# A change to a kernel

A Trainium2 kernel in raw Bass. Each change is traced through the code before it is run; then its result is given, and at the end why.

## The inputs

From the reference program:

~~~python
D_MODEL = 1024
BATCH = 1
SEQ = 512
DEPTH = 1
DEC_BATCH = 1
DEC_SEQ = 32
PAST_LEN = 256
CHUNK = 64
EPS = 1e-6
NEG = -1e30
N_HEADS_A = 16
N_KV_A = 4
GROUP_A = N_HEADS_A // N_KV_A
HEAD_DIM_A = D_MODEL // N_HEADS_A
WINDOW = 128
WIN_CHUNKS = WINDOW // CHUNK
BAND = (WIN_CHUNKS + 1) * CHUNK
N_HEADS_B = 4
DV_B = D_MODEL // N_HEADS_B
DK_B = DV_B // 2
GATE_RANK = 16
GATE_TAU = 16.0
GLA_BLOCK = 16
D_FF = (((8 * D_MODEL + 2) // 3 + 255) // 256) * 256
WA_Q = N_HEADS_A * HEAD_DIM_A
WA_KV = N_KV_A * HEAD_DIM_A
WB_K = N_HEADS_B * DK_B
WB_V = N_HEADS_B * DV_B
SPLIT_SIZES = (WA_Q, WA_KV, WA_KV, WB_K, WB_K, WB_V, WB_V, GATE_RANK, D_MODEL, D_MODEL)
SPLIT_POINTS = tuple(int(v) for v in np.cumsum(SPLIT_SIZES)[:-1])
P_IN = int(sum(SPLIT_SIZES))
kernel_name = "hybrid_swa_sink_gla_stream_step"
_drawn_inputs = setup_inputs
def setup_inputs(seed: int = 0) -> dict:
    key = jax.random.key(seed)
    ks = jax.random.split(key, 20)
    nrm = lambda k, shape, s: jax.random.normal(k, shape, jnp.float32) * s
    L = min(WINDOW, PAST_LEN)
    return {
        "x_prompt": nrm(ks[0], (BATCH, SEQ, D_MODEL), 1.0),
        "x_sample": nrm(ks[1], (DEC_BATCH, DEC_SEQ, D_MODEL), 1.0),
        "cache_swa_k": nrm(ks[2], (DEPTH, DEC_BATCH, L, N_KV_A, HEAD_DIM_A), 1.0),
        "cache_swa_v": nrm(ks[3], (DEPTH, DEC_BATCH, L, N_KV_A, HEAD_DIM_A), 1.0),
        "state_gla": nrm(ks[4], (DEPTH, DEC_BATCH, N_HEADS_B, DK_B, DV_B), 0.5),
        "w_in": nrm(ks[5], (DEPTH, D_MODEL, P_IN), D_MODEL ** -0.5),
        "w_a2": nrm(ks[6], (DEPTH, GATE_RANK, WB_K), GATE_RANK ** -0.5),
        "b_a": nrm(ks[7], (DEPTH, WB_K), 0.1),
        "g_q": 1.0 + nrm(ks[8], (DEPTH, HEAD_DIM_A), 0.02),
        "g_k": 1.0 + nrm(ks[9], (DEPTH, HEAD_DIM_A), 0.02),
        "sinks": nrm(ks[10], (DEPTH, N_HEADS_A), 0.5),
        "g_ob": 1.0 + nrm(ks[11], (DEPTH, DV_B), 0.02),
        "w_out": nrm(ks[12], (DEPTH, D_MODEL, D_MODEL), D_MODEL ** -0.5),
        "g_mix": 1.0 + nrm(ks[13], (DEPTH, D_MODEL), 0.02),
        "g_ffn": 1.0 + nrm(ks[14], (DEPTH, D_MODEL), 0.02),
        "w_gate": nrm(ks[15], (DEPTH, D_MODEL, D_FF), D_MODEL ** -0.5),
        "w_up": nrm(ks[16], (DEPTH, D_MODEL, D_FF), D_MODEL ** -0.5),
        "w_down": nrm(ks[17], (DEPTH, D_FF, D_MODEL), D_FF ** -0.5),
    }
def setup_inputs(seed=0):
    import zlib
    import numpy as np
    out = dict(_drawn_inputs(seed))
    spreads = {}
    factors = {'g_q': 40.533, 'sinks': 200.0, 'g_ob': 8.0, 'g_ffn': 4.048}
    for name, (base, spread) in spreads.items():
        noise = np.random.default_rng([zlib.crc32(name.encode()), seed]).standard_normal(out[name].shape)
        drawn = base * np.exp(spread * noise) if base else spread * noise
        out[name] = __import__('jax').numpy.asarray(drawn.astype(out[name].dtype))
    for name, factor in factors.items():
        out[name] = (out[name] * factor).astype(out[name].dtype)
    return out
~~~

## The kernel

This version passes the check below. Parts that the changes do not touch are left out, as marked.

~~~python
from contextlib import ExitStack
import numpy as np
import concourse.bass as bass
from concourse import mybir
F32 = mybir.dt.float32
F32R = mybir.dt.float32r
ALU = mybir.AluOpType
ACT = mybir.ActivationFunctionType
P = 128
D = 1024
SEQ = 512
DEC = 32
T = SEQ + DEC
TH = T // 2
KC = D // P
# ... lines 16 to 19 left out
HEADS_B, DK, DV = 4, 128, 256
# ... lines 21 to 25 left out
RING = 4
LN_EXP, EXP_TANH = "natural_log_exp_and_others", "exp_and_others"
TOK = [(j * P, P) for j in range(SEQ // P)] + [(SEQ, DEC)]
NJ = len(TOK)
SJ = NJ - 1
# ... lines 31 to 45 left out
IN_TILES = input_tiles()
N_IN = len(IN_TILES)
TILE_OF = {(kind, i): n for n, (kind, i, _) in enumerate(IN_TILES)}
OUT0 = N_IN
FF_GROUPS = [8, 8, 6]
GU0, DN0 = [], []
_n = OUT0 + KC
for _m in FF_GROUPS:
    GU0.append(_n)
    DN0.append(_n + 2 * _m)
    _n += 2 * _m + KC
N_TILES = _n
# ... lines 58 to 64 stand in the diff
NU = len(UNITS)
# ... lines 66 to 72 stand in the diff
def gla_tile(h, step):
    return 7 + 4 * h + (0, 1, 1, 2)[step]
# ... lines 75 to 77 left out
GLA_FINISH = [n + (2 if h == HEADS_B - 1 else 1) for h, n in enumerate(GLA_INPUTS)]
# ... lines 79 to 85 left out
NORMS = norm_order()
def unit_shape(u):
    g, j, par = UNITS[u]
    heads = (4 * g + par, 4 * g + 2 + par)
    lo = P if j == 0 else 0
    hi = P + DEC if j == SJ else 2 * P
    return g, j, par, heads, TOK[j][1], lo, hi
def mixer_program(nc, x_prompt, x_sample, cache_k, cache_v, state, w_in, w_a2, b_a, g_q, g_k, sinks,
                  g_ob, w_out, g_mix, g_ffn, w_gate, w_up, w_down,
                  y_prompt, y_sample, nk_p, nv_p, ns_p, nk_s, nv_s, ns_s):
    with ExitStack() as ctx:
        def sem(name):
            return ctx.enter_context(nc.semaphore(name))
        def tensor(where, name, shape, dt=F32):
            return where.enter_context(nc.sbuf_tensor(name, shape, dt))
        h_hi = tensor(ctx, "h_hi", [P, KC, T], F32R)
        h_lo = tensor(ctx, "h_lo", [P, KC, T], F32R)
        wraw = tensor(ctx, "wraw", [P, RING, KC, P])
        w_hi = tensor(ctx, "w_hi", [P, RING, KC, P], F32R)
        w_lo = tensor(ctx, "w_lo", [P, RING, KC, P], F32R)
        ident = tensor(ctx, "ident", [P, P])
        ones = tensor(ctx, "ones", [P, P])
        head_ones = tensor(ctx, "head_ones", [P, P])
        param = tensor(ctx, "param", [P, 24])
# ... lines 110 to 113 left out
        sq = tensor(ctx, "sq", [P, 2, T])
        rs = tensor(ctx, "rs", [P, T])
        rt = tensor(ctx, "rt", [P, T])
        rv = tensor(ctx, "rv", [P, T])
        G_MIX, G_FFN, B_A, G_OB, G_Q, G_K = 0, 8, 16, 20, 22, 23
        mix = ExitStack()
# ... lines 120 to 140 left out
        S = tensor(gla, "S", [P, 3, DV])
# ... lines 142 to 165 left out
        es = tensor(att_mem, "es", [P, NB, 2])
        sm = tensor(att_mem, "sm", [P, NB, 2])
# ... lines 168 to 201 stand in the diff
            return ap.rearrange("p (b n) -> p b n", b=2)
        wload = [sem(f"wload{r}") for r in range(RING)]
        w_split = sem("w_split")
        pool_step = sem("pool_step")
        gemm_done = sem("gemm_done")
        set_free = [sem("set_free0"), sem("set_free1")]
        post_done = sem("post_done")
        in_x = [sem(f"in_x{j}") for j in range(NJ)]
        in_small = sem("in_small")
        in_caches = sem("in_caches")
        hi_done = sem("hi_done")
# ... lines 213 to 227 left out
        norm_done = sem("norm_done")
# ... lines 229 to 248 left out
        out_sem = sem("out_sem")
        s_out = [sem("s_out0"), sem("s_out1")]
        qk_done = sem("qk_done")
# ... lines 252 to 254 left out
        pt_done = sem("pt_done")
# ... lines 256 to 259 left out
        gb_used = sem("gb_used")
# ... lines 261 to 263 left out
        xt_done = sem("xt_done")
        xt_ok = sem("xt_ok")
        x2_sq = sem("x2_sq")
        x2_sum = sem("x2_sum")
        x2_ssq = sem("x2_ssq")
# ... lines 269 to 277 stand in the diff
        y_ok = sem("y_ok")
        y_out = [sem("y_out0"), sem("y_out1")]
        block = ctx.enter_context(nc.Block())
        @block.sync
        def _(sp):
            def load_rows(js):
                for j in js:
                    t0, nt = TOK[j]
                    src = x_sample[0] if j == SJ else x_prompt[0, t0:t0 + nt, :]
                    sp.dma_start(xtok[0:nt, j, :], src).then_inc(in_x[j], 16)
# ... lines 288 to 290 left out
            for dst, src in [
# ... lines 292 to 298 left out
                sp.dma_start(dst, src).then_inc(in_small, 16)
            for n, (_kind, _i, runs) in enumerate(IN_TILES):
                if n == 1:
                    sp.wait_ge(in_small, 16 * N_SMALL)
                    sp.wait_ge(in_x[SJ], 16)
                if n >= RING:
                    sp.wait_ge(w_split, n - RING + 1)
                at = 0
                for col, width in runs:
                    src = w_in[0, :, col:col + width].rearrange("(k p) n -> p k n", p=P)
                    sp.dma_start(wraw[:, n % RING, :, at:at + width], src).then_inc(
                        wload[n % RING], 32 // len(runs))
                    at += width
                if n == RING - 1:
                    for dst, src in [(wa2[:, :], w_a2[0]),
                                     (kc_tok[:, :], cache_k[0, 0].rearrange("t h d -> t (h d)")),
# ... lines 315 to 339 stand in the diff
            pool.memset(cmask[:, :], 1.0).then_inc(pool_step, 1)
            pool.wait_ge(pool_step, 2)
            pool.affine_select(out=ident[:, :], in_=ident[:, :], compare_op=ALU.not_equal, fill=1.0,
# ... lines 343 to 349 left out
            pool.affine_select(out=cm, in_=cm, compare_op=ALU.is_ge, fill=0.0, base=0,
                               pattern=[[-32, 4], [0, 32]], channel_multiplier=1).then_inc(const_pool, 1)
# ... lines 352 to 367 stand in the diff
                for b in range(2):
                    cols = slice(b * TH, (b + 1) * TH)
                    o = ps[:, 512 * b:512 * b + TH]
                    pe.matmul(o, w_hi[:, slot, kc, :], b_hi[:, kc, cols], start=(kc == 0), stop=False)
                    pe.matmul(o, w_hi[:, slot, kc, :], b_lo[:, kc, cols], start=False, stop=False)
                    mm = pe.matmul(o, w_lo[:, slot, kc, :], b_hi[:, kc, cols], start=False, stop=(kc == last))
                return mm
# ... lines 375 to 380 left out
            def turn_input(c):
# ... lines 382 to 386 left out
                for j, (t0, nt) in enumerate(TOK):
                    mm = pe.transpose(TURNED[c % 3][:, t0:t0 + nt], xtok[0:nt, j, c * P:(c + 1) * P],
                                      ident[0:nt, 0:nt])
                mm.then_inc(x_turned, 1)
            for c in range(3):
                turn_input(c)
            def gate_logits(h):
                pe.wait_ge(set_free[0], 1)
# ... lines 395 to 537 left out
            for n in range(N_IN):
                pe.wait_ge(w_split, n + 1)
                if n >= 2:
                    pe.wait_ge(set_free[n % 2], uses_before(n))
                for kc in range(KC):
                    if n == 0:
                        if kc == 0:
                            pe.wait_ge(param_ok, 2)
                        pe.wait_ge(h_ok, kc + 1)
                    mm = chunk(n % RING, G[n % 2], kc, KC - 1, h_hi, h_lo)
                    if kc == KC - 1:
                        mm.then_inc(gemm_done, 1)
# ... lines 550 to 563 stand in the diff
                pe.wait_ge(w_split, n + 1)
                pe.wait_ge(set_free[n % 2], uses_before(n))
                for kc in range(KC):
                    if i == 0:
                        pe.wait_ge(m_lo_ok, kc + 1)
                    m_hi, m_lo = (e_hi, e_lo) if kc < EARLY else (h_hi, h_lo)
                    mm = chunk(n % RING, G[n % 2], kc, KC - 1, m_hi, m_lo)
                    if kc == KC - 1:
                        mm.then_inc(gemm_done, 1)
                    if i == 1 and kc == 2:
# ... lines 574 to 576 left out
            def turn_rows(i):
                n = DN0[-1] + i
                pe.wait_ge(set_free[n % 2], uses_before(n) + 1)
                if i >= 2:
                    pe.wait_ge(y_ok, i - 1)
# ... lines 582 to 636 stand in the diff
            def link(ins):
# ... lines 638 to 653 stand in the diff
                nt = TOK[j][1]
                act.wait_ge(in_x[j], 16)
                if k >= 2:
                    act.wait_ge(x_sq, k - 1)
                act.activation((G[1], X[0])[k % 2][0:nt, :], xtok[0:nt, j, :], ACT.Square,
                               accum_out=rv[0:nt, j:j + 1]).then_inc(x_sq, 1)
            act.wait_ge(x_sq, len(ROWS_ACT))
            act.wait_ge(x_sums, len(ROWS_DVE))
            link(act.activation(rs[:, 0:NJ], rv[:, 0:NJ], ACT.Ln, scale=1.0 / D, bias=eps[:, :]))
            act.activation(rt[:, 0:NJ], rs[:, 0:NJ], ACT.Exp, scale=-0.5).then_inc(r_ok, 1)
# ... lines 664 to 671 left out
            for c in range(KC):
# ... lines 673 to 675 left out
                act.activation(h_hi[:, c, :], TURNED[c % 3][:, 0:T], ACT.Copy,
                               scale=param[:, G_MIX + c:G_MIX + c + 1]).then_inc(h_hi_ok, 1)
            high_part(3)
            def gate_logs(h):
# ... lines 680 to 682 left out
                act.activation(h2(tB[:, 0:T]), halves(X[h % 2]), ACT.Abs,
                               bias=param[:, B_A + h:B_A + h + 1]).then_inc(z_abs, 1)
# ... lines 685 to 804 left out
            def slot(u):
# ... lines 806 to 809 left out
            def merged_high_part(i):
                act.wait_ge(m_ok, i + 1)
                dst = e_hi if i < EARLY else h_hi
                act.activation(dst[:, i, :], obT[:, i, :], ACT.Copy).then_inc(m_hi_ok, 1)
            for n in range(N_IN):
# ... lines 815 to 817 left out
                if n >= 1 and IN_TILES[n - 1][0] in ("kA", "qA"):
                    act.wait_ge(set_free[(n - 1) % 2], uses_before(n - 1) + 2)
# ... lines 820 to 833 left out
                if n == TILE_OF["ga", 0]:
                    act.preload_act_table_set(EXP_TANH)
# ... lines 836 to 841 stand in the diff
                    for i in range(EARLY, SOON):
                        merged_high_part(i)
# ... lines 844 to 848 left out
                if n < N_IN - 1:
                    high_part(n + RING)
# ... lines 851 to 859 left out
            high_part(N_IN - 1 + RING)
            act.wait_ge(out_sem, 64)
            for i in range(KC):
                n = OUT0 + i
                act.wait_ge(xt_done, i + 1)
# ... lines 865 to 897 stand in the diff
                    act.wait_ge(y_out[i % 2], 32 * (i // 2))
                link(act.activation(ytok[:, i % 2, 0:4, :], X[i % 2][:, 0:SEQ].rearrange("p (j n) -> p j n", n=P),
                                    ACT.Copy))
                act.activation(ytok[0:DEC, i % 2, SJ, :], X[i % 2][0:DEC, SEQ:SEQ + P], ACT.Copy).then_inc(y_ok, 1)
                act.wait_ge(y_ok, i + 1)
                c = slice(i * P, (i + 1) * P)
# ... lines 904 to 914 stand in the diff
        @block.vector
        def _(dve):
            steps = [0]
            def link(ins):
                steps[0] += 1
                ins.then_inc(dve_step, 1)
                dve.wait_ge(dve_step, steps[0])
            def refine(x, r, t, done=None):
                link(dve.scalar_tensor_tensor(out=t, in0=x, scalar=-0.5, in1=r, op0=ALU.mult, op1=ALU.mult))
# ... lines 924 to 929 left out
            dve.memset(ones[:, :], 1.0).then_inc(const_dve, 1)
            dve.memset(rv[:, 0:NJ], 1.0).then_inc(const_dve, 1)
# ... lines 932 to 939 left out
            for k, j in enumerate(ROWS_DVE):
                dve.wait_ge(in_x[j], 16)
                if k >= 1:
                    dve.wait_ge(x_sums, k)
                dve.tensor_tensor_reduce(X[1][:, :], xtok[:, j, :], xtok[:, j, :], 1.0, 0.0, ALU.mult, ALU.add,
                                         rv[:, j:j + 1]).then_inc(x_sums, 1)
# ... lines 946 to 1166 left out
            def merge(i):
                dve.wait_ge(oa_ok, 2 * NJ * (i // 2 + 1))
                dve.tensor_tensor(obT[:, i, :], obT[:, i, :], gaT[:, i, :], ALU.add).then_inc(m_ok, 1)
            def merged_low_part(i):
                dve.wait_ge(m_hi_ok, i + 1)
                hi, lo = (e_hi, e_lo) if i < EARLY else (h_hi, h_lo)
# ... lines 1173 to 1175 left out
            for n in range(N_IN):
# ... lines 1177 to 1194 left out
                    if n == GLA_FINISH[h]:
                        gla_inputs(h, 1)
# ... lines 1197 to 1202 stand in the diff
                    for i in range(EARLY, SOON):
                        merged_low_part(i)
                gates(n)
                slot(2 * (n - UNIT0) + 1)
# ... lines 1207 to 1217 left out
            def add_squares(c):
                dve.wait_ge(x2_sq, c + 1)
                if c >= 1:
                    dve.wait_ge(x2_sum, c)
# ... lines 1222 to 1231 stand in the diff
                n = OUT0 + i
                dve.wait_ge(gemm_done, n + 1)
                dve.wait_ge(xt_ok, i + 1)
# ... lines 1235 to 1291 stand in the diff
         (1, 1, HEADS_B, DK, DV), (1, 1, DEC, KV_A, HD), (1, 1, DEC, KV_A, HD), (1, 1, HEADS_B, DK, DV)]
def kernel(**inputs):
# ... lines 1294 to 1297 left out
    for name in _INS:
        a = np.ascontiguousarray(inputs[name])
        arrays[f"in_{name}_dram"] = a
        args.append(nc.dram_tensor(f"in_{name}_dram", a.shape, mybir.dt.from_np(a.dtype),
                                   kind="ExternalInput").ap())
    for i, shape in enumerate(_OUTS):
        args.append(nc.dram_tensor(f"out_{i}_dram", shape, F32, kind="ExternalOutput").ap())
# ... lines 1305 to 1307 left out
~~~

## The check

Each version is built for the chip and then run in the instruction-level simulator with its race detector on. The run must end, and the outputs must be finite and agree with the reference within bounds. A version can fail by a data race, a semaphore race, a deadlock, NaN or inf, wrong values, a read of memory that it has not written, or a refusal by the build. The simulator fills memory that was never written with NaN and refuses most reads of bytes that still belong to an earlier tile.

## Change 1, to the kernel above

~~~diff
--- before.py
+++ after.py
@@ -58,7 +58,16 @@
 N_SMALL = 7
 USES = [2 if kind in ("vB", "vA", "kA", "qA") else 1 for kind, _, _ in IN_TILES]
 USES += [1] * (N_TILES - N_IN)
+PAIRS = [(g, GU0[g] + 2 * i) for g, m in enumerate(FF_GROUPS) for i in range(m)]
+FIRST = [sum(FF_GROUPS[:g]) for g in range(len(FF_GROUPS))]
+PAIR_OF = {}
+for _q, (_g, _n) in enumerate(PAIRS):
+    PAIR_OF[_n] = PAIR_OF[_n + 1] = _q
+    USES[_n] = USES[_n + 1] = 0
+HK = KC // 2
 POST_TILES = [n for n in range(N_IN) if USES[n] == 2]
+def gemms(n):
+    return sum(m not in PAIR_OF for m in range(n))
 def uses_before(n):
     return sum(USES[m] for m in range(n % 2, n, 2))
 UNITS = [(g, j, par) for g in range(KV_A) for j in range(NJ) for par in range(2)]
@@ -66,7 +75,7 @@
 NB = 4
 LAG_T, LAG_V = 3, 4
 UNIT0 = TILE_OF["ga", 1]
-EARLY = 3
+EARLY = 2
 SOON = 5
 KEYS_OUT = TILE_OF["qA", 2]
 BIAS0 = TILE_OF["qA", 1]
@@ -168,34 +177,50 @@
         den = tensor(att_mem, "den", [P, NB, 2])
         rd = tensor(att_mem, "rd", [P, NB, 2])
         att_mem.close()
+        rows = ExitStack()
+        tensor(rows, "gap_gaT", [P, 2 * KC, T])
+        xtok = tensor(rows, "xtok", [P, NJ, D])
+        rows.close()
+        mix.close()
+        f_mem = ExitStack()
+        fa_hi = tensor(f_mem, "fa_hi", [P, HK, 2, TH], F32R)
+        fa_lo = tensor(f_mem, "fa_lo", [P, HK, 2, TH], F32R)
         early = ExitStack()
+        tensor(early, "gap_hi", [P, HK - 1, 5, TH])
         e_hi = tensor(early, "e_hi", [P, EARLY, T], F32R)
+        early.close()
+        fb_hi = tensor(f_mem, "fb_hi", [P, HK, 5, TH], F32R)
+        early = ExitStack()
+        tensor(early, "gap_lo", [P, HK - 1, 5, TH])
         e_lo = tensor(early, "e_lo", [P, EARLY, T], F32R)
         early.close()
-        rows = ExitStack()
-        ffn_work = ExitStack()
-        tensor(rows, "gap_gaT", [P, KC, T])
-        x2T = tensor(rows, "x2T", [P, KC, T])
-        xtok = tensor(rows, "xtok", [P, NJ, D])
-        xTi = tensor(rows, "xTi", [P, 2, T])
-        x2g = tensor(rows, "x2g", [P, 2, T])
-        rows.close()
-        tensor(ffn_work, "gap_rows", [P, 2 * KC, T])
-        ft = tensor(ffn_work, "ft", [P, 2, T])
-        fs = tensor(ffn_work, "fs", [P, 2, T])
-        fa = tensor(ffn_work, "fa", [P, 2, T])
-        fg = tensor(ffn_work, "fg", [P, 2, T])
-        ytok = tensor(ffn_work, "ytok", [P, 2, NJ, P])
-        ffn_work.close()
-        mix.close()
-        f_mem = ExitStack()
-        f_hi = tensor(f_mem, "f_hi", [P, KC, T], F32R)
-        f_lo = tensor(f_mem, "f_lo", [P, KC, T], F32R)
+        fb_lo = tensor(f_mem, "fb_lo", [P, HK, 5, TH], F32R)
+        x2T = tensor(f_mem, "x2T", [P, KC, T])
+        c_hi = [tensor(f_mem, "c_hi0", [P, 3, HK, P], F32R)]
+        c_lo = [tensor(f_mem, "c_lo0", [P, 3, HK, P], F32R)]
+        csum = tensor(f_mem, "csum", [P, 3, HK, P])
+        merge_mem = ExitStack()
+        xcol = tensor(merge_mem, "xcol", [P, 2, NJ, P])
+        xTi = tensor(merge_mem, "xTi", [P, 2, T])
+        fin = tensor(merge_mem, "fin", [P, 5, TH])
+        merge_mem.close()
+        c_hi.append(tensor(f_mem, "c_hi1", [P, 3, HK, P], F32R))
+        c_lo.append(tensor(f_mem, "c_lo1", [P, 3, HK, P], F32R))
+        up = tensor(f_mem, "up", [P, T])
+        u2 = tensor(f_mem, "u2", [P, TH])
+        u3 = tensor(f_mem, "u3", [P, TH])
+        p1 = tensor(f_mem, "p1", [P, TH])
         f_mem.close()
+        sg, tn = sq[:, 0, :], sq[:, 1, :]
+        out_mem = ExitStack()
+        ytok = tensor(out_mem, "ytok", [P, 2, NJ, P])
+        out_mem.close()
         G = [ctx.enter_context(nc.psum_tensor(f"G{s}", [P, 2 * 512], F32)) for s in range(2)]
         X = [ctx.enter_context(nc.psum_tensor(f"X{s}", [P, 2 * 512], F32)) for s in range(2)]
         XB = [X[b // 2][:, 512 * (b % 2):512 * (b % 2) + 512] for b in range(4)]
         TURNED = [X[0], X[1], G[1]]
+        BANKS = [[G[1][:, 0:TH], G[1][:, 512:512 + TH], G[0][:, 0:TH], G[0][:, 512:512 + TH]],
+                 [X[0][:, 0:TH], X[0][:, 512:512 + TH], X[1][:, 0:TH], X[1][:, 512:512 + TH]]]
         def halves(ps):
             return ps[:, :].rearrange("p (b n) -> p b n", b=2)[:, :, 0:TH]
         def h2(ap):
@@ -269,9 +294,18 @@
         f_in = sem("f_in")
         f_hi_ok = sem("f_hi_ok")
         f_ok = sem("f_ok")
+        in_xcol = [sem("in_xcol0"), sem("in_xcol1")]
+        fin_ok = sem("fin_ok")
+        sums_ok = sem("sums_ok")
+        c_hi_ok = sem("c_hi_ok")
+        c_lo_ok = sem("c_lo_ok")
+        c_lo4_ok = sem("c_lo4_ok")
+        prod_done = sem("prod_done")
+        p1_ok = sem("p1_ok")
+        evicted = sem("evicted")
+        gate_ok = sem("gate_ok")
         silu_ok = sem("silu_ok")
-        fs_ok = sem("fs_ok")
-        fr_ok = sem("fr_ok")
+        fa_ok = sem("fa_ok")
         mid_hi_ok = sem("mid_hi_ok")
         mid_ok = sem("mid_ok")
         yt_done = sem("yt_done")
@@ -315,25 +349,37 @@
                                      (vc[:, :], cache_v[0, 0].rearrange("t h d -> t (h d)")),
                                      (Sin[:, :, :], state[0, 0].rearrange("h k v -> k h v"))]:
                         sp.dma_start(dst, src).then_inc(in_caches, 16)
-            def stream(n0, turns, source, kc=KC):
-                with sp.Fori(0, turns) as i:
-                    for t in range(RING):
-                        sp.wait_ge(w_split, i * RING + (n0 + t - RING + 1))
-                        slot = (n0 + t) % RING
-                        sp.dma_start(wraw[:, slot, 0:kc, :], source(i, t)).then_inc(wload[slot], 32)
-            def block_of(w, row0, kc, col):
-                return w[0, row0:row0 + kc * P, bass.ds(col, P)].rearrange("(k p) n -> p k n", p=P)
-            stream(OUT0, 1, lambda i, t: block_of(w_out, 0, KC, t * P))
-            sp.wait_ge(pt_done, NU)
-            load_rows(range(NJ))
-            stream(OUT0 + RING, KC // RING - 1, lambda i, t: block_of(w_out, 0, KC, (i + 1) * (RING * P) + t * P))
-            f0 = 0
+            def weights(n, w, row0, kc, col):
+                sp.wait_ge(w_split, n - RING + 1)
+                if n - RING in PAIR_OF:
+                    sp.wait_ge(sums_ok, PAIR_OF[n - RING] + 1)
+                src = w[0, row0:row0 + kc * P, col:col + P].rearrange("(k p) n -> p k n", p=P)
+                sp.dma_start(wraw[:, n % RING, 0:kc, :], src).then_inc(wload[n % RING], 32)
+            def residual(i):
+                if i >= 2:
+                    sp.wait_ge(xt_done, i - 1)
+                c = slice(i * P, (i + 1) * P)
+                sp.dma_start(xcol[:, i % 2, 0:SJ, :], x_prompt[0, :, c].rearrange("(j p) n -> p j n", p=P))\
+                    .then_inc(in_xcol[i % 2], 16)
+                sp.dma_start(xcol[0:DEC, i % 2, SJ, :], x_sample[0, :, c]).then_inc(in_xcol[i % 2], 16)
+            for i in range(RING):
+                weights(OUT0 + i, w_out, 0, KC, i * P)
+            sp.wait_ge(gb_used, KC)
+            sp.wait_ge(qk_done, NU)
+            residual(0)
+            residual(1)
+            for i in range(RING, KC):
+                weights(OUT0 + i, w_out, 0, KC, i * P)
+                residual(i - 2)
             for g, m in enumerate(FF_GROUPS):
-                stream(GU0[g], 2 * m // RING, lambda i, t: block_of(
-                    (w_gate, w_up)[t % 2], 0, KC, i * (2 * P) + (f0 + t // 2) * P))
-                stream(DN0[g], KC // RING, lambda i, t: block_of(
-                    w_down, f0 * P, m, i * (RING * P) + t * P), kc=m)
-                f0 += m
+                for i in range(m):
+                    c = (FIRST[g] + i) * P
+                    weights(GU0[g] + 2 * i, w_gate, 0, KC, c)
+                    weights(GU0[g] + 2 * i + 1, w_up, 0, KC, c)
+                    if g == 0 and i < 2:
+                        residual(KC - 2 + i)
+                for i in range(KC):
+                    weights(DN0[g] + i, w_down, FIRST[g] * P, m, i * P)
         @block.gpsimd
         def _(pool):
             pool.memset(ident[:, :], 0.0).then_inc(pool_step, 1)
@@ -352,16 +398,15 @@
             def low_part(slot):
                 pool.tensor_tensor(w_lo[:, slot, :, :], wraw[:, slot, :, :],
                                    w_hi[:, slot, :, :].bitcast(F32), ALU.subtract).then_inc(w_split, 1)
-            for n in range(RING):
-                pool.wait_ge(hi_done, n + 1)
-                low_part(n)
-            with pool.Fori(1, N_TILES // RING) as i:
-                for t in range(RING):
-                    pool.wait_ge(hi_done, i * RING + (t + 1))
-                    low_part(t)
-            for n in range(N_TILES // RING * RING, N_TILES):
+            def sums_low_part(q):
+                pool.wait_ge(c_hi_ok, 2 * q + 1)
+                pool.tensor_tensor(c_lo[q % 2][:, 0:2], csum[:, 0:2], c_hi[q % 2][:, 0:2].bitcast(F32),
+                                   ALU.subtract).then_inc(c_lo_ok, 1)
+            for n in range(N_TILES):
                 pool.wait_ge(hi_done, n + 1)
                 low_part(n % RING)
+                if n in PAIR_OF and n - 1 in PAIR_OF and PAIR_OF[n] == PAIR_OF[n - 1]:
+                    sums_low_part(PAIR_OF[n])
         @block.tensor
         def _(pe):
             def chunk(slot, ps, kc, last, b_hi, b_lo):
@@ -550,14 +595,13 @@
                     for step, args in beside.get((n, kc), ()):
                         step(*args)
             def turn_residual(i):
+                pe.wait_ge(in_xcol[i % 2], 32 * (i // 2 + 1))
                 if i == 0:
-                    for j in range(NJ):
-                        pe.wait_ge(in_x[j], 32)
                     pe.wait_ge(oa_ok, NU)
                 else:
                     pe.wait_ge(xt_ok, i)
                 for j, (t0, nt) in enumerate(TOK):
-                    mm = pe.transpose(X[0][:, t0:t0 + nt], xtok[0:nt, j, i * P:(i + 1) * P], ident[0:nt, 0:nt])
+                    mm = pe.transpose(X[0][:, t0:t0 + nt], xcol[0:nt, i % 2, j, :], ident[0:nt, 0:nt])
                 mm.then_inc(xt_done, 1)
             for i in range(KC):
                 n = OUT0 + i
@@ -582,55 +626,85 @@
                 for j, (t0, nt) in enumerate(TOK):
                     mm = pe.transpose(X[i % 2][0:nt, j * P:(j + 1) * P], x2T[:, i, t0:t0 + nt], ident[:, :])
                 mm.then_inc(yt_done, 1)
-            for n in range(GU0[0], GU0[0] + RING):
+            def product(bank, a_hi, a_lo, b_hi, b_lo, adds=False, ready=None):
+                for kc in range(HK):
+                    if ready is not None:
+                        pe.wait_ge(f_ok, ready + kc + 1)
+                    pe.matmul(bank, a_hi[:, kc, :], b_hi[:, kc, :], start=(kc == 0 and not adds), stop=False,
+                              skip_group_check=adds)
+                    pe.matmul(bank, a_hi[:, kc, :], b_lo[:, kc, :], start=False, stop=False, skip_group_check=adds)
+                    mm = pe.matmul(bank, a_lo[:, kc, :], b_hi[:, kc, :], start=False,
+                                   stop=(kc == HK - 1), skip_group_check=adds)
+                mm.then_inc(prod_done, 1)
+            def x2_squares():
+                pe.wait_ge(x2_sum, KC)
+                pe.wait_ge(xt_ok, KC)
+                for b in range(2):
+                    mm = pe.matmul(X[1][:, 512 * b:512 * b + TH], ones[:, :],
+                                   rv[:, b * TH:(b + 1) * TH], start=True, stop=True)
+                mm.then_inc(x2_ssq, 1)
+            def gate_up(q):
+                g, n = PAIRS[q]
+                s, r0, r1 = q % 2, n % RING, (n + 1) % RING
+                b1, b5, b6, b7 = BANKS[s]
+                k1, k2 = slice(0, HK), slice(HK, KC)
+                now = (lambda kc0: kc0) if q == 0 else (lambda kc0: None)
+                if q >= 2:
+                    pe.wait_ge(evicted, 6 * (q - 1))
+                if q == 1:
+                    pe.wait_ge(norm_done, len(NORMS) + 1)
+                if q == FIRST[g] and g == 0:
+                    pe.wait_ge(set_free[1], uses_before(n))
+                elif q == FIRST[g]:
+                    for r in range(2):
+                        pe.wait_ge(set_free[r], uses_before(DN0[g - 1] + KC + r))
                 pe.wait_ge(w_split, n + 1)
-                pe.wait_ge(set_free[n % 2], uses_before(n))
-                for kc in range(KC):
-                    if n == GU0[0]:
-                        pe.wait_ge(f_ok, kc + 1)
-                    mm = chunk(n % RING, G[n % 2], kc, KC - 1, f_hi, f_lo)
-                    if kc == KC - 1:
-                        mm.then_inc(gemm_done, 1)
-                    if n == GU0[0] and kc == KC - 1:
-                        pe.wait_ge(x2_sum, KC)
-                        for b in range(2):
-                            mm = pe.matmul(X[1][:, 512 * b:512 * b + TH], ones[:, :],
-                                           rv[:, b * TH:(b + 1) * TH], start=True, stop=True)
-                        mm.then_inc(x2_ssq, 1)
+                product(b1, w_hi[:, r0, k1], w_lo[:, r0, k1], fa_hi[:, :, 0], fa_lo[:, :, 0],
+                        ready=now(0))
+                pe.wait_ge(c_lo_ok, q + 1)
+                product(b5, c_hi[s][:, 0], c_lo[s][:, 0], fa_hi[:, :, 1], fa_lo[:, :, 1])
+                if q == 0:
+                    pe.wait_ge(set_free[0], uses_before(n + 1))
+                product(b6, c_hi[s][:, 1], c_lo[s][:, 1], fb_hi[:, :, 3], fb_lo[:, :, 3], ready=now(HK))
+                if q == 0:
+                    x2_squares()
+                pe.wait_ge(w_split, n + 2)
+                product(b7, w_hi[:, r1, k1], w_lo[:, r1, k1], fb_hi[:, :, 2], fb_lo[:, :, 2])
+                pe.wait_ge(p1_ok, q + 1)
+                product(b1, w_hi[:, r0, k2], w_lo[:, r0, k2], fb_hi[:, :, 0], fb_lo[:, :, 0], adds=True)
+                pe.wait_ge(evicted, 6 * q + 2)
+                product(b7, w_hi[:, r1, k2], w_lo[:, r1, k2], fb_hi[:, :, 4], fb_lo[:, :, 4], adds=True)
+                pe.wait_ge(evicted, 6 * q + 3)
+                pe.wait_ge(c_lo4_ok, q + 1)
+                product(b5, c_hi[s][:, 2], c_lo[s][:, 2], fb_hi[:, :, 1], fb_lo[:, :, 1], adds=True)
+            def turn_rows(i):
+                n = DN0[-1] + i
+                pe.wait_ge(set_free[n % 2], uses_before(n) + 1)
+                if i >= 2:
+                    pe.wait_ge(y_ok, i - 1)
+                for j, (t0, nt) in enumerate(TOK):
+                    mm = pe.transpose(X[i % 2][0:nt, j * P:(j + 1) * P], x2T[:, i, t0:t0 + nt], ident[:, :])
+                mm.then_inc(yt_done, 1)
             for g, m in enumerate(FF_GROUPS):
-                with pe.Fori(1 if g == 0 else 0, 2 * m // RING) as i:
-                    for t in range(RING):
-                        n = GU0[g] + t
-                        pe.wait_ge(w_split, i * RING + (n + 1))
-                        pe.wait_ge(set_free[n % 2], i * 2 + uses_before(n))
-                        for kc in range(KC):
-                            mm = chunk(n % RING, G[n % 2], kc, KC - 1, f_hi, f_lo)
-                        mm.then_inc(gemm_done, 1)
-                before = sum(FF_GROUPS[:g])
-                if g < len(FF_GROUPS) - 1:
-                    with pe.Fori(0, KC // RING) as i:
-                        for t in range(RING):
-                            n = DN0[g] + t
-                            pe.wait_ge(w_split, i * RING + (n + 1))
-                            pe.wait_ge(set_free[n % 2], i * 2 + uses_before(n))
-                            for kc in range(m):
-                                if t == 0:
-                                    pe.wait_ge(mid_ok, before + kc + 1)
-                                mm = chunk(n % RING, G[n % 2], kc, m - 1, h_hi, h_lo)
-                            mm.then_inc(gemm_done, 1)
-                else:
-                    for i in range(KC):
-                        n = DN0[g] + i
-                        pe.wait_ge(w_split, n + 1)
-                        pe.wait_ge(set_free[n % 2], uses_before(n))
-                        for kc in range(m):
-                            if i == 0:
-                                pe.wait_ge(mid_ok, before + kc + 1)
-                            mm = chunk(n % RING, G[n % 2], kc, m - 1, h_hi, h_lo)
-                        mm.then_inc(gemm_done, 1)
+                for q in range(FIRST[g], FIRST[g] + m):
+                    gate_up(q)
+                for i in range(KC):
+                    n = DN0[g] + i
+                    pe.wait_ge(w_split, n + 1)
+                    pe.wait_ge(set_free[n % 2], uses_before(n))
+                    if i < 2:
+                        pe.wait_ge(evicted, 6 * (FIRST[g] + m - 1))
+                    for kc in range(m):
+                        if i == 0:
+                            pe.wait_ge(mid_ok, FIRST[g] + kc + 1)
+                        mm = chunk(n % RING, G[n % 2], kc, m - 1, h_hi, h_lo)
+                    mm.then_inc(gemm_done, 1)
+                    if g == len(FF_GROUPS) - 1:
+                        if i == 0:
+                            pe.wait_ge(evicted, 6 * len(PAIRS))
                         if i >= 1:
                             turn_rows(i - 1)
-                    turn_rows(KC - 1)
+            turn_rows(KC - 1)
         @block.scalar
         def _(act):
             steps = [0]
@@ -638,16 +712,22 @@
                 steps[0] += 1
                 ins.then_inc(act_step, 1)
                 act.wait_ge(act_step, steps[0])
-            def high_part(n, turn=None):
-                slot = n % RING
-                if turn is None:
-                    act.wait_ge(wload[slot], 32 * (n // RING + 1))
-                    if n >= RING:
-                        act.wait_ge(gemm_done, n - RING + 1)
-                else:
-                    act.wait_ge(wload[slot], turn * 32 + 32 * (n // RING + 1))
-                    act.wait_ge(gemm_done, turn * RING + (n - RING + 1))
-                act.activation(w_hi[:, slot, :, :], wraw[:, slot, :, :], ACT.Copy).then_inc(hi_done, 1)
+            def high_part(n):
+                act.wait_ge(wload[n % RING], 32 * (n // RING + 1))
+                before = n - RING
+                if before in PAIR_OF:
+                    act.wait_ge(prod_done, 7 * (PAIR_OF[before] + 1))
+                elif before >= 0:
+                    act.wait_ge(gemm_done, gemms(before + 1))
+                if n in PAIR_OF and PAIRS[PAIR_OF[n]][1] != n:
+                    act.wait_ge(sums_ok, PAIR_OF[n] + 1)
+                act.activation(w_hi[:, n % RING, :, :], wraw[:, n % RING, :, :], ACT.Copy).then_inc(hi_done, 1)
+            def sums_high_part(q, part):
+                act.wait_ge(sums_ok, q + 1)
+                if q >= 2:
+                    act.wait_ge(prod_done, 7 * (q - 1))
+                b = slice(0, 2) if part == 0 else slice(2, 3)
+                act.activation(c_hi[q % 2][:, b], csum[:, b], ACT.Copy).then_inc(c_hi_ok, 1)
             act.preload_act_table_set(LN_EXP)
             act.wait_ge(const_dve, 3)
             for k, j in enumerate(ROWS_ACT):
@@ -836,6 +916,7 @@
                 slot(2 * (n - UNIT0))
                 if n == N_IN - 1:
                     act.wait_ge(m_ok, 2 * EARLY)
+                    act.wait_ge(out_sem, 64)
                     for i in range(EARLY):
                         merged_high_part(i)
                     act.wait_ge(gemm_done, N_IN)
@@ -865,33 +946,63 @@
                 if i >= 2:
                     act.wait_ge(set_free[n % 2], uses_before(n))
                 act.activation(xTi[:, i % 2, :], X[0][:, 0:T], ACT.Copy).then_inc(xt_ok, 1)
-                act.wait_ge(f_in, i + 1)
+                act.wait_ge(fin_ok, i + 1)
+                dst, src = (fa_hi[:, i], fin[:, 0:2]) if i < HK else (fb_hi[:, i - HK], fin[:, :])
+                act.activation(dst, src, ACT.Copy).then_inc(f_hi_ok, 1)
                 if i >= 2:
                     act.wait_ge(x2_sum, i - 1)
                 act.activation(sq[:, i % 2, :], x2T[:, i, :], ACT.Square).then_inc(x2_sq, 1)
-                act.activation(f_hi[:, i, :], x2g[:, i % 2, :], ACT.Copy).then_inc(f_hi_ok, 1)
-                high_part(n + RING)
+                if n + RING < GU0[0] + 2:
+                    high_part(n + RING)
+                if i == KC - 2:
+                    sums_high_part(0, 0)
+                    sums_high_part(0, 1)
             act.preload_act_table_set(LN_EXP)
             act.wait_ge(norm_done, len(NORMS) + 1)
             root()
             act.preload_act_table_set(EXP_TANH)
-            before = 0
+            def gate_tanh(q):
+                act.wait_ge(gate_ok, q + 1)
+                if q >= 1:
+                    act.wait_ge(mid_ok, q)
+                act.activation(tn, sg, ACT.Tanh, scale=0.5).then_inc(silu_ok, 1)
+            def copy_p1(q):
+                act.wait_ge(prod_done, 7 * q + 1)
+                if q >= 1:
+                    act.wait_ge(evicted, 6 * (q - 1) + 1)
+                act.activation(p1[:, :], BANKS[q % 2][0], ACT.Copy).then_inc(p1_ok, 1)
+            def mid_high_part(q):
+                g, _ = PAIRS[q]
+                act.wait_ge(fa_ok, q + 1)
+                if q == FIRST[g] and g >= 1:
+                    act.wait_ge(gemm_done, gemms(DN0[g - 1] + KC))
+                act.activation(h_hi[:, q - FIRST[g], :], tn, ACT.Copy).then_inc(mid_hi_ok, 1)
             for g, m in enumerate(FF_GROUPS):
-                with act.Fori(0, m // 2) as i:
-                    for r in range(2):
-                        n = GU0[g] + 2 * r
-                        act.wait_ge(set_free[n % 2], i * 2 + (uses_before(n) + 1))
-                        act.activation(ft[:, r, :], fg[:, r, :], ACT.Tanh, scale=0.5).then_inc(silu_ok, 1)
-                        high_part(n + RING, i)
-                        act.wait_ge(set_free[(n + 1) % 2], i * 2 + (uses_before(n + 1) + 1))
-                        act.activation(h_hi[:, bass.ds(i * 2 + r, 1), :], fa[:, r:r + 1, :], ACT.Copy)\
-                            .then_inc(mid_hi_ok, 1)
-                        high_part(n + 1 + RING, i)
-                before += m
-                if g < len(FF_GROUPS) - 1:
-                    with act.Fori(0, KC // RING) as i:
-                        for t in range(RING):
-                            high_part(DN0[g] + t + RING, i)
+                for q in range(FIRST[g], FIRST[g] + m):
+                    more = q + 1 < FIRST[g] + m
+                    first = PAIRS[q + 1][1] if more else DN0[g]
+                    copy_p1(q) if q == 0 else None
+                    high_part(first)
+                    if q > FIRST[g]:
+                        gate_tanh(q - 1)
+                    copy_p1(q) if q > 0 else None
+                    high_part(first + 1)
+                    if more:
+                        sums_high_part(q + 1, 0)
+                    if q > FIRST[g]:
+                        mid_high_part(q - 1)
+                    if more:
+                        sums_high_part(q + 1, 1)
+                gate_tanh(FIRST[g] + m - 1)
+                mid_high_part(FIRST[g] + m - 1)
+                if g == len(FF_GROUPS) - 1:
+                    break
+                for i in range(2, KC):
+                    high_part(DN0[g] + i)
+                high_part(GU0[g + 1])
+                high_part(GU0[g + 1] + 1)
+                for part in range(2):
+                    sums_high_part(FIRST[g + 1], part)
             def rows_out(i):
                 act.wait_ge(yt_done, i + 1)
                 if i >= 2:
@@ -904,11 +1015,12 @@
                 act.dma_start(y_prompt[0, :, c].rearrange("(j p) n -> p j n", p=P), ytok[:, i % 2, 0:4, :])\
                     .then_inc(y_out[i % 2], 16)
                 act.dma_start(y_sample[0, :, c], ytok[0:DEC, i % 2, SJ, :]).then_inc(y_out[i % 2], 16)
-            for i in range(KC):
-                if DN0[-1] + RING + i < N_TILES:
-                    high_part(DN0[-1] + RING + i)
-                if i >= 1:
-                    rows_out(i - 1)
+            for i in range(2, KC):
+                high_part(DN0[-1] + i)
+                if i >= RING:
+                    rows_out(i - RING)
+            for i in range(RING, KC - 1):
+                rows_out(i)
             rows_out(KC - 1)
             for s in range(2):
                 act.wait_ge(y_out[s], 32 * KC // 2)
@@ -1197,6 +1309,7 @@
                 slot(2 * (n - UNIT0))
                 if n == N_IN - 1:
                     dve.wait_ge(m_ok, 2 * EARLY)
+                    dve.wait_ge(qk_done, NU)
                     for i in range(EARLY):
                         merged_low_part(i)
                     dve.wait_ge(gemm_done, N_IN)
@@ -1222,10 +1335,74 @@
                     dve.tensor_tensor(rv[:, :], rv[:, :], sq[:, c % 2, :], ALU.add).then_inc(x2_sum, 1)
                 else:
                     dve.tensor_copy(rv[:, :], sq[:, 0, :]).then_inc(x2_sum, 1)
+            def ffn_input(c):
+                gain = lambda i: param[:, G_FFN + i:G_FFN + i + 1]
+                raw_ab = fin[:, 0:2, :].rearrange("p a n -> p (a n)")
+                link(dve.tensor_scalar(raw_ab, x2T[:, c, :], gain(c), None, ALU.mult))
+                if c < HK:
+                    dve.tensor_tensor(fin[:, 1, :], fin[:, 1, :], fin[:, 0, :], ALU.subtract).then_inc(fin_ok, 1)
+                    return
+                was = x2T[:, c - HK, :]
+                link(dve.scalar_tensor_tensor(out=fin[:, 2, :], in0=was[:, TH:T], scalar=gain(c - HK),
+                                              in1=fin[:, 1, :], op0=ALU.mult, op1=ALU.subtract))
+                link(dve.scalar_tensor_tensor(out=fin[:, 3, :], in0=was[:, 0:TH], scalar=gain(c - HK),
+                                              in1=fin[:, 2, :], op0=ALU.mult, op1=ALU.subtract))
+                dve.tensor_tensor(fin[:, 4, :], fin[:, 0, :], fin[:, 3, :], ALU.subtract).then_inc(fin_ok, 1)
             def f_low_part(c):
+                dve.wait_ge(fin_ok, c + 1)
                 dve.wait_ge(f_hi_ok, c + 1)
-                dve.tensor_tensor(f_lo[:, c, :], x2g[:, c % 2, :], f_hi[:, c, :].bitcast(F32), ALU.subtract)\
-                    .then_inc(f_ok, 1)
+                lo, hi, src = (fa_lo[:, c], fa_hi[:, c], fin[:, 0:2]) if c < HK else \
+                    (fb_lo[:, c - HK], fb_hi[:, c - HK], fin[:, :])
+                link(dve.tensor_tensor(lo, src, hi.bitcast(F32), ALU.subtract))
+                dve.sem_inc(f_ok, 1)
+            def sums(q):
+                _, n = PAIRS[q]
+                r0, r1 = n % RING, (n + 1) % RING
+                dve.wait_ge(wload[r0], 32 * (n // RING + 1))
+                dve.wait_ge(wload[r1], 32 * ((n + 1) // RING + 1))
+                if q >= 1:
+                    dve.wait_ge(c_lo_ok, q)
+                    dve.wait_ge(c_lo4_ok, q)
+                a11, a12 = wraw[:, r0, 0:HK], wraw[:, r0, HK:KC]
+                a21, a22 = wraw[:, r1, 0:HK], wraw[:, r1, HK:KC]
+                link(dve.tensor_tensor(csum[:, 0], a21, a22, ALU.add))
+                dve.tensor_tensor(a21, a21, a11, ALU.subtract)
+                link(dve.tensor_tensor(csum[:, 1], csum[:, 0], a11, ALU.subtract))
+                dve.tensor_tensor(csum[:, 2], a12, csum[:, 1], ALU.subtract).then_inc(sums_ok, 1)
+            def sums_low_part(q):
+                dve.wait_ge(c_hi_ok, 2 * q + 2)
+                dve.tensor_tensor(c_lo[q % 2][:, 2], csum[:, 2], c_hi[q % 2][:, 2].bitcast(F32), ALU.subtract)\
+                    .then_inc(c_lo4_ok, 1)
+            def evict_early(q):
+                b1, b5, b6, b7 = BANKS[q % 2]
+                dve.wait_ge(prod_done, 7 * q + 3)
+                dve.wait_ge(p1_ok, q + 1)
+                dve.tensor_tensor(u2[:, :], b6, p1[:, :], ALU.add).then_inc(evicted, 1)
+                dve.wait_ge(evicted, 6 * q + 1)
+                dve.wait_ge(prod_done, 7 * q + 4)
+                dve.tensor_tensor(u3[:, :], b7, u2[:, :], ALU.add).then_inc(evicted, 1)
+                dve.wait_ge(evicted, 6 * q + 2)
+                dve.tensor_tensor(up[:, TH:T], b5, u3[:, :], ALU.add).then_inc(evicted, 1)
+            def evict_late(q):
+                b1, b5, b6, b7 = BANKS[q % 2]
+                dve.wait_ge(prod_done, 7 * q + 5)
+                dve.tensor_tensor(sg[:, 0:TH], b1, rt[:, 0:TH], ALU.mult).then_inc(evicted, 1)
+                dve.wait_ge(prod_done, 7 * q + 6)
+                dve.tensor_tensor(up[:, 0:TH], b7, u2[:, :], ALU.add).then_inc(evicted, 1)
+                dve.wait_ge(prod_done, 7 * q + 7)
+                dve.tensor_tensor(sg[:, TH:T], b5, u2[:, :], ALU.add).then_inc(evicted, 1)
+                dve.wait_ge(evicted, 6 * q + 6)
+                dve.tensor_tensor(sg[:, TH:T], sg[:, TH:T], rt[:, TH:T], ALU.mult).then_inc(gate_ok, 1)
+            def gated(q):
+                dve.wait_ge(silu_ok, q + 1)
+                link(dve.scalar_tensor_tensor(out=tn, in0=tn, scalar=1.0, in1=sg, op0=ALU.add, op1=ALU.mult))
+                link(dve.scalar_tensor_tensor(out=tn, in0=tn, scalar=0.5, in1=rt[:, :], op0=ALU.mult,
+                                              op1=ALU.mult))
+                dve.tensor_tensor(tn, tn, up[:, :], ALU.mult).then_inc(fa_ok, 1)
+            def mid_low_part(q):
+                i = q - FIRST[PAIRS[q][0]]
+                dve.wait_ge(mid_hi_ok, q + 1)
+                dve.tensor_tensor(h_lo[:, i, :], tn, h_hi[:, i, :].bitcast(F32), ALU.subtract).then_inc(mid_ok, 1)
             dve.wait_ge(qk_done, NU)
             dve.wait_ge(out_sem, 64)
             for i in range(KC):
@@ -1235,57 +1412,43 @@
                 dve.tensor_tensor(h2(x2T[:, i, :]), halves(G[n % 2]), h2(xTi[:, i % 2, :]), ALU.add)\
                     .then_inc(set_free[n % 2], 1)
                 dve.wait_ge(set_free[n % 2], uses_before(n) + 1)
-                if i >= 2:
-                    dve.wait_ge(f_ok, i - 1)
-                dve.tensor_scalar(x2g[:, i % 2, :], x2T[:, i, :], param[:, G_FFN + i:G_FFN + i + 1], None,
-                                  ALU.mult).then_inc(f_in, 1)
-                if i >= 1:
-                    f_low_part(i - 1)
-                    add_squares(i - 1)
-            f_low_part(KC - 1)
-            add_squares(KC - 1)
+                ffn_input(i)
+                f_low_part(i)
+                add_squares(i)
+                if i == KC - 3:
+                    sums(0)
+                if i == KC - 2:
+                    sums_low_part(0)
             k = len(NORMS)
             dve.wait_ge(x2_ssq, 1)
             mean_square(X[1], 1.0 / D, (norm_done, 1))
             dve.wait_ge(norm_done, k + 1)
             dve.wait_ge(r_ok, k + 2)
             refine(rv[:, :], rt[:, :], rs[:, :])
-            dve.wait_ge(xt_done, KC)
-            before = 0
             for g, m in enumerate(FF_GROUPS):
-                with dve.Fori(0, m // 2) as i:
-                    for r in range(2):
-                        n = GU0[g] + 2 * r
-                        s, s1 = n % 2, (n + 1) % 2
-                        gate = i * 2 + (before + r + 1)
-                        dve.wait_ge(gemm_done, i * RING + (n + 1))
-                        dve.tensor_tensor(h2(fg[:, r, :]), halves(G[s]), h2(rt[:, :]), ALU.mult)\
-                            .then_inc(set_free[s], 1)
-                        dve.wait_ge(set_free[s], i * 2 + (uses_before(n) + 1))
-                        dve.wait_ge(silu_ok, gate)
-                        dve.scalar_tensor_tensor(out=fs[:, r, :], in0=ft[:, r, :], scalar=1.0,
-                                                 in1=fg[:, r, :], op0=ALU.add, op1=ALU.mult)\
-                            .then_inc(fs_ok, 1)
-                        dve.wait_ge(fs_ok, gate)
-                        dve.scalar_tensor_tensor(out=fs[:, r, :], in0=fs[:, r, :], scalar=0.5,
-                                                 in1=rt[:, :], op0=ALU.mult, op1=ALU.mult)\
-                            .then_inc(fr_ok, 1)
-                        dve.wait_ge(fr_ok, gate)
-                        dve.wait_ge(gemm_done, i * RING + (n + 2))
-                        dve.tensor_tensor(h2(fa[:, r, :]), h2(fs[:, r, :]), halves(G[s1]), ALU.mult)\
-                            .then_inc(set_free[s1], 1)
-                        dve.wait_ge(set_free[s1], i * 2 + (uses_before(n + 1) + 1))
-                        dve.wait_ge(mid_hi_ok, gate)
-                        at = bass.ds(i * 2 + r, 1)
-                        dve.tensor_tensor(h_lo[:, at, :], fa[:, r:r + 1, :], h_hi[:, at, :].bitcast(F32),
-                                          ALU.subtract).then_inc(mid_ok, 1)
-                before += m
-                with dve.Fori(0, KC // RING) as i:
-                    for t in range(RING):
-                        n = DN0[g] + t
-                        dve.wait_ge(gemm_done, i * RING + (n + 1))
-                        x = x2T[:, bass.ds(i * RING + t, 1), :].rearrange("p a (b n) -> p (a b) n", b=2)
-                        dve.tensor_tensor(x, halves(G[n % 2]), x, ALU.add).then_inc(set_free[n % 2], 1)
+                for q in range(FIRST[g], FIRST[g] + m):
+                    more = q + 1 < FIRST[g] + m
+                    if more:
+                        sums(q + 1)
+                    if q > FIRST[g]:
+                        gated(q - 1)
+                    evict_early(q)
+                    if q > FIRST[g]:
+                        mid_low_part(q - 1)
+                    if more:
+                        sums_low_part(q + 1)
+                    evict_late(q)
+                gated(FIRST[g] + m - 1)
+                mid_low_part(FIRST[g] + m - 1)
+                for i in range(KC):
+                    n = DN0[g] + i
+                    dve.wait_ge(gemm_done, gemms(n + 1))
+                    x = x2T[:, i, :]
+                    dve.tensor_tensor(h2(x), halves(G[n % 2]), h2(x), ALU.add).then_inc(set_free[n % 2], 1)
+                    if i == KC - 3 and g < len(FF_GROUPS) - 1:
+                        sums(FIRST[g + 1])
+                    if i == KC - 2 and g < len(FF_GROUPS) - 1:
+                        sums_low_part(FIRST[g + 1])
 _INS = ["x_prompt", "x_sample", "cache_swa_k", "cache_swa_v", "state_gla", "w_in", "w_a2", "b_a", "g_q", "g_k",
         "sinks", "g_ob", "w_out", "g_mix", "g_ffn", "w_gate", "w_up", "w_down"]
 _OUTS = [(1, SEQ, D), (1, DEC, D), (1, 1, WINDOW, KV_A, HD), (1, 1, WINDOW, KV_A, HD),
~~~

### Trace

**Step 1. The hunks in order.**
- Constants: `PAIRS`, `FIRST`, `PAIR_OF`, `gemms`, `HK = 4`; `USES` becomes 0 for gate/up tiles; `EARLY` goes from 3 to 2.
- Memory: `rows`, `f_mem`, `early`, `merge_mem` and `out_mem` are laid out anew, with `fa_*`, `fb_*`, `c_*`, `csum`, `xcol`, `fin`, `up`, `u2`, `u3`, `p1`. `BANKS` names four banks in G and four in X.
- Semaphores: `prod_done`, `evicted`, `sums_ok`, `c_*_ok` and others are added, `fs_ok` and `fr_ok` dropped.
- SP: loops unrolled, `residual` loads `xcol`.
- Pool: unrolled, plus `sums_low_part`.
- PE: `turn_residual` reads `xcol`; `product`, `x2_squares`, `gate_up` are new; down tiles unrolled.
- ACT: new `high_part`, `sums_high_part`, `gate_tanh`, `copy_p1`, `mid_high_part`; an `out_sem` wait before the early parts.
- DVE: `ffn_input`, `sums`, evictions, `gated`, and a `qk_done` wait.

**Step 2. Is the seven-product algebra right?** With a11, a12 the gate halves and a21, a22 the up halves: `csum0` = a21+a22, slot r1's first half becomes a21−a11, `csum1` = csum0−a11, `csum2` = a12−csum1. On the input side `fin` holds b21, b22, b12−b22, b11−b12+b22, b21−fin3. Bank b7 gets (a21−a11)(b12−b22), then a22·(b21−T2). `u2` = P1+P6. Up right = P5+P7+u2, up left = P7−P4+u2, gate left = P1+P2, gate right = P5+P3+u2. These are the Winograd identities, signs included.

**Step 3. Do the weight sums race with slot reuse?** `sums` alters r1 in `wraw`. ACT's copy of r1 waits `sums_ok >= q+1`, Pool's low part follows `hi_done`, and SP's refill waits both `w_split` and `sums_ok`. The next `csum` write waits `c_lo_ok` and `c_lo4_ok` at q, each of which follows the high copy. Closed.

**Step 4. Does new memory clobber live data?** From the start of the mix region in bytes: `fa_hi` 0–8704, `fa_lo` –17408, `fb_hi` –39168, `fb_lo` –60928, `x2T` –78336. `e_hi` takes 33728–38080, which lies in `fb_hi[:, 3]` (33728–39168), and `e_lo` takes 55488–59840, in `fb_lo[:, 3]`. Those are written for c = 7, after `gemm_done >= OUT0+8`, so the out GEMMs have finished with them. What the mixer holds at those bytes is in left-out lines, so the added `out_sem` and `qk_done` waits cannot be measured against it.

**Step 5. Do the first pairs run?** q = 0: `copy_p1(0)` waits `prod_done` 1; PE continues to product 4 and then needs `p1_ok` 1. DVE evicts b6 at `prod_done` 3, b7 at 4, then b5, making `evicted` 3; PE waits 2 before adding to b7 and 3 before b5. The late evictions bring it to 6. q = 1 uses X behind `norm_done`. q = 2 waits `evicted >= 6`, pair 0 fully out. ACT's `high_part(65)` waits `prod_done >= 7`, pair 0's last product, and all of that product's waits precede it elsewhere. q = 7 behaves as a middle trip; the down tiles with i < 2 wait `evicted >= 42`, which clears pair 6 from G. No stall here.

**Step 6. What parity do the tiles have?** `SPLIT_SIZES` sums to 1024+256+256+512+512+1024+1024+16+1024+1024 = 6672 columns, which is 52 tiles of 128 and 16 columns over: 53 tiles, if each column is taken once. The tile list is left out, but two printed facts agree. `gate_up` uses `set_free[1]` with `uses_before(n)` at the first pair, meaningful for odd n. The removed Pool tail over `N_TILES // RING * RING` had work only if `N_TILES`, N_IN + 76, is not a multiple of 4. So OUT0 = 53, GU0 = 61, 85, 109 and DN0 = 77, 101, 121: every group begins odd.

**Step 7. Do the set_free waits at q = 0 match?** `set_free[1]` is compared with `uses_before(61)`, the sum over odd tiles, and `set_free[0]` with `uses_before(62)`, the sum over even tiles. Producers increment `set_free[n % 2]`. Both match.

**Step 8. And at q = 8, where g = 1?** The lines are `for r in range(2): pe.wait_ge(set_free[r], uses_before(DN0[g - 1] + KC + r))`. DN0[0]+KC = 85.
- r = 0: `set_free[0]` is compared with `uses_before(85)`, which is `range(1, 85, 2)`, the odd tiles.
- r = 1: `set_free[1]` is compared with `uses_before(86)`, which is `range(0, 86, 2)`, the even tiles.

The index and the count are crossed. Could both totals be equal and the crossing harmless?

**Step 9. The totals.** Call E and O the even and odd uses before tile 85. The input tiles give one each, 53, plus one more for kinds `vB` (1024/128 = 8), `vA` (2), `kA` (2) and `qA` (8), 20 in all: 73. The out tiles add 8, the first down tiles 8, pairs 0. E+O = 89. An odd sum cannot split into equal halves, wherever the double-use tiles lie. So E > O or O > E.

If E > O, `set_free[1]` reaches only O, and r = 1 asks for E. If O > E, `set_free[0]` reaches only E, and r = 0 asks for O.

**Step 10. Can anything raise the short counter?** Pairs do not increment `set_free`; DVE evicts them through `evicted`. The next increments come from tiles 101 on, whose GEMMs PE issues after q = 8..15. DVE, having passed the down tiles, stops in `evict_early(8)` at `prod_done >= 59`, while PE has given 56. `copy_p1(8)` waits for 57. PE is stopped before pair 8's first product. All three remain stopped.

**Step 11. Remaining places.** The final down group waits `evicted >= 6 * len(PAIRS)` before `turn_rows`, so X is drained by then. `ytok` lies over the start of the mix region, where `fa_hi` sits; PE has read it for the last pair by then. The VectorE evictions take one PSUM input each, and GpSimd's new subtract touches SBUF only. The Trainium skill ("PSUM — Partial Sum Buffer") says a bank's first matmul of a group must clear its bits, and `start=(kc == 0 and not adds)` gives exactly that, with the added products left to accumulate.

**Step 12. Weighing.** The crossed wait at the first pair of the second FFN group is certain on every schedule, given 53 input tiles. The possible overlap of `e_hi` and `e_lo` with mixer data cannot be shown from the printed lines. The forecast is a hang: PE waits on a `set_free` count belonging to the other parity, and DVE and ACT wait on PE.

Verdict before the run: it deadlocks (chance of passing: 9 in 100).

### Result

The version deadlocked.

~~~text
DeadlockException: Deadlock detected!
simulate(): machine quiescent with 17 timeline(s) still parked — deadlock:
  core 0 I-11506: parked on SemWait { wait: SyncWait { sync_type: semaphore, id: 185, ant_name: Some("prod_done"), wait_mode: sem_ge_imm, wait_value: Some(59), wait_reg: None }, receive_overhead_ns: 11 }
  core 0 I-302: parked on SemWait { wait: SyncWait { sync_type: semaphore, id: 104, ant_name: Some("w_split"), wait_mode: sem_ge_imm, wait_value: Some(89), wait_reg: None }, receive_overhead_ns: 0 }
  core 0 I-5906: parked on SemWait { wait: SyncWait { sync_type: semaphore, id: 108, ant_name: Some("set_free1"), wait_mode: sem_ge_imm, wait_value: Some(45), wait_reg: None }, receive_overhead_ns: 12 }
  core 0 I-607: parked on SemWait { wait: SyncWait { sync_type: semaphore, id: 117, ant_name: Some("hi_done"), wait_mode: sem_ge_imm, wait_value: Some(89), wait_reg: None }, receive_overhead_ns: 35 }
[cut]
~~~

## Trying a fix

Steps 8 to 10 found this fault. I-5906 is parked on `set_free1` at 45, the even tiles' total for `uses_before(86)`; the odd counter stops at 44 of the 89. I-11506, parked on `prod_done` 59, is `evict_early(8)`. The counter's index must follow the tile's parity.

~~~diff
--- before.py
+++ after.py
@@ -658,5 +658,5 @@
                 elif q == FIRST[g]:
                     for r in range(2):
-                        pe.wait_ge(set_free[r], uses_before(DN0[g - 1] + KC + r))
+                        pe.wait_ge(set_free[(DN0[g - 1] + KC + r) % 2], uses_before(DN0[g - 1] + KC + r))
                 pe.wait_ge(w_split, n + 1)
                 product(b1, w_hi[:, r0, k1], w_lo[:, r0, k1], fa_hi[:, :, 0], fa_lo[:, :, 0],
~~~

The waits become `set_free[1]` at 44 and `set_free[0]` at 45, both reached once the first down tiles are evicted, and pair 16 uses the same line. Both G tensors stay guarded. The remaining risk lies in what the hang hid: the later groups, `turn_rows`, `ytok` over `fa_hi`, and the accuracy of the seven-product form. The printed waits of those parts appear to close, so a pass is likely. Chance of passing: 82 in 100.

The patched version passed the check.

The run confirms that with index and count of one parity the program ends, race-free in the simulator and within the bounds; the patched version was not run on a chip. The patch cures the fault: it keeps both waits with their counts, and it gives up no overlap and no part of the change. The same line serves the third group, where `DN0[1] + KC` = 109 is odd too, so no second place needs mending.

## Why change 1 failed

The rule comes from the code: `.then_inc(set_free[n % 2], 1)` makes each counter count tiles of its own parity, and `uses_before(n)` sums tiles of n's parity, so the index and the count of a wait must belong to the same parity. The earlier kernel did so: `pe.wait_ge(set_free[n % 2], i * 2 + uses_before(n))`. A chip would hang too: the hang guide in the Trainium skill lists unsatisfiable semaphore waits as a cause.

The trace in hindsight. The forecast of a hang was right. Steps 8, 9 and 10 decided it and hold: crossed indices, an odd total, and no later increment.

Step 9 left open which parity is larger; the count on `set_free1` settles it as E > O, so r = 1 parks. Step 6 rested on the left-out tile list, and the same count agrees with it. Step 4 left open the mixer's data under `e_hi` and `e_lo`; the patched version has the same layout and passed in the simulator, which says nothing about a chip.

To carry over. When a wait on a counter chosen by tile parity is rewritten with a loop index, put real tile numbers into both the semaphore index and the count, and check that they have the same parity.
